# A change to a kernel

A Trainium2 kernel in Tile. Each change is traced through the code before it is run; then its result is given, and at the end why.

## The inputs

From the reference program:

~~~python
D_MODEL = 1024
BATCH = 1
SEQ = 512
DEPTH = 2
GRID_W = 64
CTX_LEN = 256
CHUNK = 128
A_GROUPS = 4
A_W = D_MODEL // 2
A_GROUP_DIM = A_W // A_GROUPS
B_HEAD_DIM = 64
B_W = D_MODEL // 2
B_HEADS = B_W // B_HEAD_DIM
WIN_H = 8
WIN_W = 16
MIX_IN = 2 * A_W + 3 * B_W
MIX_OUT = A_W + B_W
CONV_K = 31
CONV_W = D_MODEL
FFN = 4 * D_MODEL
N_EVEN = (DEPTH + 1) // 2
N_ODD = DEPTH // 2
EPS = 1e-6
NEG = -1e30
kernel_name = "hybrid_gmlp_natten_conformer_dit"
_drawn_inputs = setup_inputs
def setup_inputs(seed: int = 0) -> dict:
    key = jax.random.key(seed)
    ks = jax.random.split(key, 24)
    f32 = jnp.float32
    nrm = lambda k, shape, s: jax.random.normal(k, shape, f32) * s
    D = D_MODEL
    return {
        "x": nrm(ks[0], (BATCH, SEQ, D), 1.0),
        "c": nrm(ks[1], (BATCH, D), 1.0),
        "ctx": nrm(ks[2], (BATCH, CTX_LEN, D), 1.0),
        "c_ctx": nrm(ks[3], (D,), 1.0),
        "w_mod": nrm(ks[4], (DEPTH, D, 6 * D), 0.5 * D ** -0.5),
        "b_mod": nrm(ks[5], (DEPTH, 6 * D), 0.02),
        "norm_g": 1.0 + nrm(ks[6], (DEPTH, 2, D), 0.05),
        "w_in": nrm(ks[7], (N_EVEN, D, MIX_IN), D ** -0.5),
        "w_out": nrm(ks[8], (N_EVEN, MIX_OUT, D), MIX_OUT ** -0.5),
        "ln_v_g": 1.0 + nrm(ks[9], (N_EVEN, A_W), 0.05),
        "w_sp": nrm(ks[10], (N_EVEN, A_GROUPS, CHUNK, CHUNK), CHUNK ** -0.5),
        "b_sp": 1.0 + nrm(ks[11], (N_EVEN, A_GROUPS, CHUNK), 0.1),
        "rpb": nrm(ks[12], (N_EVEN, B_HEADS, 2 * WIN_H - 1, 2 * WIN_W - 1), 0.1),
        "w_pw1": nrm(ks[13], (N_ODD, D, 2 * CONV_W), D ** -0.5),
        "b_pw1": nrm(ks[14], (N_ODD, 2 * CONV_W), 0.02),
        "w_dw": nrm(ks[15], (N_ODD, CONV_K, CONV_W), CONV_K ** -0.5),
        "b_dw": nrm(ks[16], (N_ODD, CONV_W), 0.02),
        "ln_c_g": 1.0 + nrm(ks[17], (N_ODD, CONV_W), 0.05),
        "ln_c_b": nrm(ks[18], (N_ODD, CONV_W), 0.02),
        "w_pw2": nrm(ks[19], (N_ODD, CONV_W, D), CONV_W ** -0.5),
        "b_pw2": nrm(ks[20], (N_ODD, D), 0.02),
        "w_ff1": nrm(ks[21], (DEPTH, D, FFN), D ** -0.5),
        "w_ff2": nrm(ks[22], (DEPTH, FFN, D), FFN ** -0.5),
        "final_g": 1.0 + nrm(ks[23], (D,), 0.05),
    }
def setup_inputs(seed=0):
    import zlib
    import numpy as np
    out = dict(_drawn_inputs(seed))
    spreads = {}
    factors = {'ctx': 129.424,
     'ln_v_g': 7.194,
     'b_sp': 3.472,
     'rpb': 52.464,
     'b_pw1': 8.0,
     'b_dw': 8.0,
     'ln_c_g': 6.062,
     'ln_c_b': 28.23,
     'b_pw2': 8.0,
     'c_ctx': 8.0}
    for name, (base, spread) in spreads.items():
        noise = np.random.default_rng([zlib.crc32(name.encode()), seed]).standard_normal(out[name].shape)
        drawn = base * np.exp(spread * noise) if base else spread * noise
        out[name] = __import__('jax').numpy.asarray(drawn.astype(out[name].dtype))
    for name, factor in factors.items():
        out[name] = (out[name] * factor).astype(out[name].dtype)
    return out
~~~

## The kernel

This version passes the check below. Lines that stand in the diff are not repeated here, as marked.

~~~python
# ... lines 1 to 3 stand in the diff
import concourse.tile as tile
from concourse import mybir
from concourse._compat import with_exitstack
F32 = mybir.dt.float32
F32R = mybir.dt.float32r
AF = mybir.ActivationFunctionType
ALU = mybir.AluOpType
AX = mybir.AxisListType
P = 128
D = 1024
KC = D // P
T = 512
TC = 256
H = T // 2
EPS = 1e-6
NEG = -1e30
# ... lines 20 to 25 stand in the diff
V_LNV = V_FG + 8
V_BPW1 = V_LNV + 4
V_WDW = V_BPW1 + 16
V_BDW = V_WDW + 8 * CONV_K
V_LCG = V_BDW + 8
V_LCB = V_LCG + 8
V_BPW2 = V_LCB + 8
# ... lines 33 to 42 stand in the diff
@with_exitstack
def body(ctx: ExitStack, tc: tile.TileContext, I: dict, out: bass.AP):
    nc = tc.nc
    act, dve, pool, pe = nc.scalar, nc.vector, nc.gpsimd, nc.tensor
    cp = ctx.enter_context(tc.tile_pool(name="consts", bufs=1))
    wp = ctx.enter_context(tc.tile_pool(name="weights", bufs=1))
    bp = ctx.enter_context(tc.tile_pool(name="blocks", bufs=1))
    pp = ctx.enter_context(tc.tile_pool(name="psum", bufs=8, space=bass.MemoryType.PSUM))
    uid = [0]
    def nm(s):
        uid[0] += 1
        return f"{s}_{uid[0]}"
    def bank():
        return pp.tile([P, 512], F32, tag="ps", name=nm("ps"))
    def blk(dt=F32, s="b"):
        return bp.tile([P, 512], dt, tag="blk", name=nm(s), bufs=24)
    def slot(dt=F32, cols=512, s="b"):
        return bp.tile([P, cols], dt, tag="tmp", name=nm(s), bufs=6)
    def small(cols=8, s="sm"):
        return bp.tile([P, cols], F32, tag="small", name=nm(s), bufs=24)
    ma = ExitStack()
    mpa = ma.enter_context(tc.tile_pool(name="mixer_a", bufs=1))
    def aslot(dt=F32, s="a"):
# ... lines 66 to 71 stand in the diff
    for k in range(KC):
        if k < 2:
            w = wp.tile([P, 2048], F32, tag="raw", name=nm("raw"), bufs=2)
        else:
# ... lines 76 to 183 stand in the diff
        def add(self, src, t0, t1):
            if self.acc is None:
                self.acc = slot(s="acc")
                assert t0 == 0
                act.activation(self.acc[:, t0:t1], src, AF.Square)
                return
            sq = slot(cols=t1 - t0, s="sq")
            act.activation(sq, src, AF.Square)
            dve.tensor_tensor(self.acc[:, t0:t1], self.acc[:, t0:t1], sq, op=ALU.add)
        def rstd(self, t0, t1):
            ps = bank()[:, : t1 - t0]
            pe.matmul(ps, ones, self.acc[:, t0:t1], start=True, stop=True)
            sd = slot(cols=t1 - t0, s="sd")
            act.activation(sd, ps, AF.Sqrt, bias=epsc, scale=1.0 / D)
            r = slot(cols=t1 - t0, s="rstd")
            dve.reciprocal(r, sd)
            return r
    def gain(norm, s):
        t = small(8, "gs")
        dve.scalar_tensor_tensor(t, s, 1.0, vcol(V_NG, norm * 8, 8), op0=ALU.add, op1=ALU.mult)
        return t
    def modulated(src, k, r, gs, sh, hi, lo, t0, t1):
        t = slot(cols=t1 - t0, s="t")
        dve.scalar_tensor_tensor(t, src, gs[:, k : k + 1], r, op0=ALU.mult, op1=ALU.mult)
        act.activation(hi, t, AF.Identity, bias=sh[:, k : k + 1])
# ... lines 209 to 230 stand in the diff
        nc.sync.dma_start(t.rearrange("p (a b) -> p a b", b=TC), I["ctxT"][:, k : k + 2, :])
        ctile += [t[:, :TC], t[:, TC:]]
# ... lines 233 to 239 stand in the diff
    for k in range(KC):
        t = blk(F32R, "hc")
        hc.append((t[:, :TC], t[:, TC:]))
        modulated(ctile[k], k, rc, cgs, csh, hc[k][0], hc[k][1], 0, TC)
    def perm(t):
        return t.rearrange("p (b r c) -> p r b c", b=8, r=8)
    def tok(t):
        return t.rearrange("p (r b c) -> p r b c", b=8, r=8)
    q_s, k_s, kc_s, v_s = {}, {}, {}, {}
    def evac_qk(m, ps, t0, t1):
        kind, p_ = m
        if kind == "q":
            for e in range(2):
                t = aslot(s="qt")
                act.activation(perm(t), tok(ps), AF.Copy, scale=kon[:, C_HEAD + e : C_HEAD + e + 1])
                pr = (aslot(F32R, "qh"), aslot(F32R, "ql"))
                split(pr[0], pr[1], t, dve.tensor_copy)
                q_s[2 * p_ + e] = pr
        else:
            t = aslot(s="kt")
            act.copy(perm(t), tok(ps))
            pr = (mslot(F32R, "kh"), mslot(F32R, "kl"))
            split(pr[0], pr[1], t, dve.tensor_copy)
            k_s[p_] = pr
    def ctx_k(p_, w, c):
        ps = bank()[:, :TC]
        for k in range(KC):
            mm3(ps, (w[0][:, k, c : c + P], w[1][:, k, c : c + P]), hc[k], k == 0, k == KC - 1)
        t = mslot(F32R, "kc")
        act.copy(t[:, :TC], ps)
        dve.tensor_tensor(t[:, TC:], ps, t[:, :TC].bitcast(F32), op=ALU.subtract)
        kc_s[p_] = (t[:, :TC], t[:, TC:])
    def evac_v(m, ps, t0, t1):
        t = aslot(s="vt")
        act.copy(perm(t), tok(ps))
        v = mp.tile([P, 7, P], F32, tag="vtok", name=nm("vtok"), bufs=2)
        pa, pb = bank(), bank()
        for i in range(4):
            pe.transpose(pa[:, i * P : (i + 1) * P], t[:, i * P : (i + 1) * P], ident)
        for i in range(3):
            pe.transpose(pb[:, i * P : (i + 1) * P], t[:, i * P + 64 : (i + 1) * P + 64], ident)
        act.copy(v[:, 0:4, :].rearrange("p a b -> p (a b)"), pa)
        act.copy(v[:, 4:7, :].rearrange("p a b -> p (a b)"), pb[:, : 3 * P])
        v_s[m] = v
    vc = [mp.tile([P, 512], F32, tag="vc", name=f"vc{i}", bufs=2) for i in range(2)]
    def ctx_v(i, w):
        for n in range(2):
            ps = bank()[:, :256]
            for k in range(KC):
                hh, hl = hc[k][0][:, n * P : (n + 1) * P], hc[k][1][:, n * P : (n + 1) * P]
                pe.matmul(ps, hh, w[0][:, k, :], start=k == 0, stop=False)
# ... lines 291 to 296 stand in the diff
        for b in range(2):
            nc.sync.dma_start(
                rev[64 * b : 64 * b + 64, :265],
# ... lines 300 to 306 stand in the diff
                dve.tensor_tensor(
                    bt[:, kind, 128 * b : 128 * b + 128].rearrange("p (b r c) -> p b r c", r=8, c=8),
                    ps[:, o : o + 248].rearrange("p (r w) -> p r w", w=31)[:, :, :16].rearrange(
                        "p r (b c) -> p b r c", c=8),
# ... lines 311 to 322 stand in the diff
        sm, pts = {}, {}
        def scores(u):
            j, e = units[u]
            b0 = KSTART[j] // 8
            hd = 2 * p_ + e
            ps = bank()
            qh = tuple(q_s[hd][i][:, j * P : (j + 1) * P] for i in range(2))
            kk = tuple(k_s[p_][i][:, b0 * 64 : b0 * 64 + 256] for i in range(2))
            mm3(ps[:, :256], qh, kk, True, True)
# ... lines 332 to 341 stand in the diff
            dg = mp.tile([P, P], F32, tag="dg", name=nm("dg"), bufs=3)
            dve.tensor_scalar(dg, ident, st[:, 2:3], None, op0=ALU.mult)
            sm[u] = s, dg
        def turn(u):
            s, dg = sm.pop(u)
            pt = bank()
            for i in range(4):
                pe.matmul(pt[:, i * P : (i + 1) * P], s[:, i * P : (i + 1) * P], dg, start=True, stop=True)
            pts[u] = mp.tile([P, 512], F32, tag="pt", name=nm("pt"), bufs=3)
            (dve.tensor_copy if u % 2 else act.copy)(pts[u], pt)
        def weigh(u):
            j, e = units[u]
            b0 = KSTART[j] // 8
            hd = 2 * p_ + e
            ptt = pts.pop(u)
            i0 = b0 // 2 if b0 % 2 == 0 else 4 + b0 // 2
            lv = [v[:, i0 + i, e * 64 : e * 64 + 64] for i in range(2)]
            lv += [vc[n][:, hd * 64 : hd * 64 + 64] for n in range(2)]
            for i in range(4):
                pe.matmul(po[e * 64 : e * 64 + 64, j * P : (j + 1) * P], lv[i],
                          ptt[:, i * P : (i + 1) * P], start=i == 0, stop=i == 3)
# ... lines 363 to 368 stand in the diff
                weigh(u - 4)
            while fillers and done < (u + 1) * nf // 12:
                fillers.pop(0)()
                done += 1
# ... lines 373 to 383 stand in the diff
    for i in range(2):
        w = wtile(w_in[8 + i])
        gemm([(2 * i, w, 0), (2 * i + 1, w, P)], h, evac_v)
        ctx_v(i, w)
        fill(2)
    for p_ in (2, 3):
        def project(e, p_=p_):
            if e == 0:
                wqk[p_] = wtile(w_in[4 + p_])
            w = wqk[p_]
            if e < 2:
                gemm([(("q", "k")[e : e + 1] + (p_,), w, e * P)], h, evac_qk)
            else:
# ... lines 397 to 408 stand in the diff
            fill(1)
        w = wg[i]
        ps = bank()[:, :256]
        for k in range(KC):
            hh, hl = h[k][0][:, n * P : (n + 1) * P], h[k][1][:, n * P : (n + 1) * P]
# ... lines 414 to 441 stand in the diff
        if m % 2 == 0:
# ... lines 443 to 448 stand in the diff
        for n in range(4):
            pe.matmul(ps[:, n * P : (n + 1) * P], gn[n][:, g * P : (g + 1) * P], wsp[:, g, :],
                      start=True, stop=True)
        s = blk(s="sgate")
# ... lines 453 to 459 stand in the diff
        y[4 + p_] = pair(s="y")
        split(y[4 + p_][0], y[4 + p_][1], yb[p_])
    for g in range(4):
        y[g] = pair(s="y")
        split(y[g][0], y[g][1], ya[g])
    mix.close()
    ma.close()
    xp = ctx.enter_context(tc.tile_pool(name="stream", bufs=1))
    x = xp.tile([P, KC, T], F32, name="x")
    xs = [x[:, k, :] for k in range(KC)]
    nc.sync.dma_start(x, I["xT"])
    def residual(gate, ss):
        def evac(m, ps, t0, t1):
            dve.scalar_tensor_tensor(x[:, m, t0:t1], ps, gate[:, m : m + 1], x[:, m, t0:t1],
                                     op0=ALU.mult, op1=ALU.add)
# ... lines 475 to 482 stand in the diff
    ss = SumSq()
    finish_gemm([I["w_out"][i] for i in range(4)], y, residual(mods[(0, 2)], ss),
                ks=[4, 5, 6, 7, 0, 1, 2, 3])
    def mlp(l, h, filln):
        nonlocal ss
        ss = SumSq()
        gate = mods[(l, 5)]
        ff = ExitStack()
        fp = ff.enter_context(tc.tile_pool(name=f"hidden{l}", bufs=1))
        hid = {}
        def evac1(m, ps, t0, t1):
            g, i = m
            if (g, i) not in hid:
                hid[(g, i)] = tuple(fp.tile([P, T], F32R, tag="hid", name=nm("hid"), bufs=32) for _ in range(2))
            hi, lo = hid[(g, i)][0][:, t0:t1], hid[(g, i)][1][:, t0:t1]
            z = slot(cols=t1 - t0, s="z")
            act.activation(z, ps, AF.Relu)
            z2 = slot(cols=t1 - t0, s="z2")
            dve.tensor_tensor(z2, z, z, op=ALU.mult)
            split(hi, lo, z2)
        def ff1(g):
            i0 = 0
            if g == 0:
                w0, w1 = wtile(I["w_ff1"][l, 0]), wtile(I["w_ff1"][l, 1])
                gemm([((0, 0), w0, 0), ((0, 1), w0, P), ((0, 2), w1, 0), ((0, 3), w1, P)],
                     h, evac1, HALVES, together=True)
                i0 = 2
            for i in range(i0, 4):
                w = wtile(I["w_ff1"][l, 4 * g + i])
                gemm([((g, 2 * i), w, 0), ((g, 2 * i + 1), w, P)], h, evac1)
                fill(filln)
        def ff2(g):
            acts = [hid[(g, k)] for k in range(KC)]
            ev = residual(gate, ss if g == 3 else None)
            for i in range(4):
                w = wtile(I["w_ff2"][l, g, i])
                gemm([(2 * i, w, 0), (2 * i + 1, w, P)], acts, ev,
                     HALVES if g == 3 and i == 3 else FULL)
                fill(filln)
        for g in range(4):
            ff1(g)
            if g:
                ff2(g - 1)
        ff2(3)
        ff.close()
    h = make_h(ss, 1, 0, 3, 4, xs)
    mlp(0, h, 1)
    h = make_h(ss, 2, 1, 0, 1, xs)
    TP = T + 2 * PAD + 1
    conv = ExitStack()
# ... lines 533 to 603 stand in the diff
    bg = small(8, "bg")
    dve.tensor_tensor(bg, vcol(V_BPW2, 0, 8), g1, op=ALU.mult)
    def evac_pw2(m, ps, t0, t1):
        t = slot(cols=t1 - t0, s="pw2")
# ... lines 608 to 622 stand in the diff
    def cols(v):
        return v.reshape(-1, P).T
    def wt(w):
        k, n = w.shape
        return w.reshape(k // P, P, n // 256, 256).transpose(2, 1, 0, 3).reshape(n // 256, P, (k // P) * 256)
    a = {}
    a["xT"] = g["x"][0].reshape(T, KC, P).transpose(2, 1, 0)
    a["ctxT"] = g["ctx"][0].reshape(TC, KC, P).transpose(2, 1, 0)
    cc = np.zeros((P, KC, 32), f)
    cc[:, :, 0] = cols(g["c"][0])
    cc[:, :, 1] = cols(g["c_ctx"])
    a["cc"] = cc
    a["cB"] = np.broadcast_to(g["c"], (P, D))
    wm = g["w_mod"]
    a["wmA"] = wm[0][:, :2048].reshape(KC, P, 2048)
    rest = np.concatenate([wm[0][:, 2048:].T, wm[1].T], 0)
    a["wmB"] = rest.reshape(40, 2, P, D).transpose(0, 2, 1, 3).reshape(40, P, 2 * D)
    vec = [cols(g["b_mod"]), cols(g["norm_g"]), cols(g["final_g"]), cols(g["ln_v_g"]), cols(g["b_pw1"]),
           g["w_dw"][0].reshape(CONV_K, KC, P).transpose(2, 1, 0).reshape(P, KC * CONV_K),
           cols(g["b_dw"]), cols(g["ln_c_g"]), cols(g["ln_c_b"]), cols(g["b_pw2"])]
    a["vec"] = np.concatenate(vec, 1)
    kon = np.zeros((P, NC_), f)
    kon[:, C_ID : C_ID + P] = np.eye(P)
    kon[:, C_ANTI : C_ANTI + P] = np.eye(P)[::-1]
    c = (np.arange(P) // 64) * 8 + np.arange(P) % 8
    for kind, sh in enumerate((0, -8, -16)):
        key = np.arange(256)
        wrel = sh + (key // 64) * 8 + key % 8
        lo = c - 8
        if kind == 0:
            lo = np.maximum(lo, 0)
        if kind == 2:
            lo = np.minimum(lo, 0)
        ok = (wrel[None, :] >= lo[:, None]) & (wrel[None, :] < lo[:, None] + 16)
        kon[:, C_MASK + kind * 256 : C_MASK + (kind + 1) * 256] = np.where(ok, 0.0, NEG)
    kon[:64, C_HEAD] = 0.125
    kon[64:, C_HEAD + 1] = 0.125
    kon[:, C_TAP : C_TAP + 32] = np.tile(np.eye(32), (4, 1))
    a["kon"] = kon
    wd = np.pad(g["w_dw"][0], ((0, 1), (0, 0))).reshape(8, 4, KC, 4, 32)
    a["w_taps"] = wd.transpose(1, 4, 2, 3, 0).reshape(P, KC, 32)
    w = g["w_in"][0]
    qk = [np.concatenate([w[:, 1024 + i * P : 1024 + (i + 1) * P], w[:, 1536 + i * P : 1536 + (i + 1) * P]], 1)
          for i in range(4)]
    a["w_in"] = wt(np.concatenate([w[:, :1024]] + qk + [w[:, 2048:]], 1))
    a["w_out"] = wt(g["w_out"][0])
    w = g["w_pw1"][0]
    a["w_pw1"] = wt(w.reshape(D, 2, KC, P).transpose(0, 2, 1, 3).reshape(D, 2 * D))
    a["w_pw2"] = wt(g["w_pw2"][0])
    a["w_ff1"] = np.stack([wt(g["w_ff1"][l]) for l in range(2)])
    a["w_ff2"] = np.stack([np.stack([wt(g["w_ff2"][l][D * i : D * (i + 1)]) for i in range(4)]) for l in range(2)])
    a["w_spT"] = g["w_sp"][0].transpose(2, 0, 1)
    a["b_sp"] = g["b_sp"][0]
    a["rpb"] = np.pad(g["rpb"][0].reshape(-1), 16)
    return {k: np.ascontiguousarray(v) for k, v in a.items()}
def kernel(**inputs):
    import concourse.bacc as _bacc
    from concourse.bass_utils import run_bass_kernel_spmd as _run
    nc = _bacc.Bacc("TRN2", target_bir_lowering=False, num_devices=1)
    arrays, args = {}, {}
    for name, a in _layout(inputs).items():
        arrays[f"in_{name}_dram"] = a
        args[name] = nc.dram_tensor(f"in_{name}_dram", a.shape, mybir.dt.from_np(a.dtype), kind="ExternalInput").ap()
    out = nc.dram_tensor("out_0_dram", (P, KC, T), F32, kind="ExternalOutput").ap()
    with tile.TileContext(nc) as tc:
        body(tc, args, out)
    r = _run(nc, [arrays], core_ids=[0])
    got = r.results[0]["out_0_dram"]
    return np.ascontiguousarray(got.reshape(P, KC, T).transpose(2, 1, 0).reshape(1, T, D))
~~~

## The check

Each version is built for the chip and then run in the instruction-level simulator with its race detector on. The run must end, and the outputs must be finite and agree with the reference within bounds. A version can fail by a data race, a semaphore race, a deadlock, NaN or inf, wrong values, a read of memory that it has not written, or a refusal by the build. The simulator fills memory that was never written with NaN and refuses most reads of bytes that still belong to an earlier tile. Tile gives a tile its slot at its first write; tiles of one tag take their slots in the order in which the code first writes them, while other ready work may be reordered; a deadlock over slots is found when the kernel is built.

## Change 1, to the kernel above

~~~diff
--- before.py
+++ after.py
@@ -1,3 +1,4 @@
+import math
 from contextlib import ExitStack
 import numpy as np
 import concourse.bass as bass
@@ -20,6 +21,7 @@
 CONV_K = 31
 PAD = CONV_K // 2
 WPRIO = 600
+NDVE = 4
 V_BMOD = 0
 V_NG = V_BMOD + 96
 V_FG = V_NG + 32
@@ -33,10 +35,10 @@
 NV = V_BPW2 + 8
 C_ID = 0
 C_ANTI = C_ID + P
-C_MASK = C_ANTI + P
-C_HEAD = C_MASK + 3 * 256
+C_HEAD = C_ANTI + P
 C_TAP = C_HEAD + 2
-NC_ = C_TAP + 32
+C_MASK = C_TAP + 32
+NC_ = C_MASK + 3 * 256
 KSTART = [0, 8, 24, 32]
 KKIND = [0, 1, 1, 2]
 SHIFT = [0, -8, -8, -16]
@@ -66,6 +68,11 @@
         return mpa.tile([P, 512], dt, tag="ablk", name=nm(s), bufs=12)
     cc = cp.tile([P, KC, 32], F32, name="cc")
     nc.sync.dma_start(cc, I["cc"])
+    x0 = []
+    for k in range(KC):
+        t = aslot(s="x0")
+        x0.append(t)
+        nc.sync.dma_start(t, I["xT"][:, k, :])
     st = ExitStack()
     sp = st.enter_context(tc.tile_pool(name="start", bufs=1))
     wmA = []
@@ -76,108 +83,27 @@
             w = sp.tile([P, 2048], F32, name=f"wmA{k}")
         nc.sync.dma_start(w, I["wmA"][k])
         wmA.append(w)
-    x0 = []
-    for k in range(KC):
-        t = aslot(s="x0")
-        x0.append(t)
-        nc.sync.dma_start(t, I["xT"][:, k, :])
     vec = cp.tile([P, NV], F32, name="vec")
     nc.sync.dma_start(vec, I["vec"])
     kon = cp.tile([P, NC_], F32, name="kon")
-    nc.sync.dma_start(kon, I["kon"])
+    nc.sync.dma_start(kon[:, :C_MASK], I["kon"][:, :C_MASK])
     ident = kon[:, C_ID : C_ID + P]
     anti = kon[:, C_ANTI : C_ANTI + P]
     ones = cp.tile([P, P], F32, name="ones")
     dve.memset(ones, 1.0)
     epsc = cp.tile([P, 1], F32, name="epsc")
     dve.memset(epsc, EPS)
+    eps4 = cp.tile([P, 1], F32, name="eps4")
+    dve.memset(eps4, 4 * EPS)
     def vcol(base, i, n=1):
         return vec[:, base + i : base + i + n]
     def raw_tile(src):
         t = wp.tile([P, 2048], F32, tag="raw", name=nm("raw"), bufs=2)
         nc.sync.dma_start(t, src)
         return t
-    sc = cp.tile([P, KC, 32], F32, name="sc")
-    act.activation(sc, cc, AF.Silu)
-    mods = {}
-    pm = bank()
-    for k in range(KC):
-        w = wmA[k]
-        for g in range(4):
-            pe.matmul(pm[32 * g : 32 * g + 32, :], sc[:, k, :], w[:, g * 512 : (g + 1) * 512],
-                      start=k == 0, stop=k == KC - 1)
-    st.close()
-    ms = slot(s="ms")
-    act.copy(ms, pm)
-    pmt = bank()
-    for j in range(4):
-        pe.transpose(pmt[:, j * P : (j + 1) * P], ms[:, j * P : (j + 1) * P], ident)
-    modA = cp.tile([P, 2, 16], F32, name="modA")
-    for v in range(2):
-        dve.tensor_tensor(
-            modA[:, v, :].rearrange("p (g j) -> p g j", j=4),
-            pmt.rearrange("p (j g m) -> p m g j", g=4, m=32)[:, v],
-            vcol(V_BMOD, 0, 16).rearrange("p (g j) -> p g j", j=4),
-            op=ALU.add,
-        )
-    mods[(0, 0)], mods[(0, 1)] = modA[:, 0, 0:8], modA[:, 0, 8:16]
-    csh, cs = modA[:, 1, 0:8], modA[:, 1, 8:16]
-    cB = cp.tile([P, D], F32, name="cB")
-    nc.sync.dma_start(cB, I["cB"])
-    act.activation(cB, cB, AF.Silu)
-    gemv_queue = []
-    def add_gemv(l, q):
-        t = cp.tile([P, 8], F32, name=f"mod{l}{q}")
-        mods[(l, q)] = t
-        for i in range(4):
-            def go(i=i, t=t, l=l, q=q):
-                n0 = l * 48 + q * 8 + 2 * i
-                w = raw_tile(I["wmB"][(n0 - 16) // 2])
-                for e in range(2):
-                    wv = w[:, e * D : (e + 1) * D]
-                    dve.tensor_tensor_reduce(
-                        out=wv, in0=wv, in1=cB, scale=1.0, scalar=vcol(V_BMOD, n0 + e),
-                        op0=ALU.mult, op1=ALU.add, accum_out=t[:, 2 * i + e : 2 * i + e + 1])
-            gemv_queue.append(go)
-    for l, q in [(0, 2), (0, 3), (0, 4), (0, 5)] + [(1, q) for q in range(6)]:
-        add_gemv(l, q)
-    def fill(n=1):
-        for _ in range(n):
-            if gemv_queue:
-                gemv_queue.pop(0)()
-    def wtile(src):
-        with tc.high_priority(offset=WPRIO):
-            return wtile_(src)
-    def wtile_(src):
-        w = raw_tile(src)
-        hi = wp.tile([P, KC, 256], F32R, tag="whi", name=nm("whi"), bufs=2)
-        lo = wp.tile([P, KC, 256], F32R, tag="wlo", name=nm("wlo"), bufs=2)
-        wv = w.rearrange("p (k c) -> p k c", c=256)
-        act.copy(hi, wv)
-        dve.tensor_tensor(lo, wv, hi.bitcast(F32), op=ALU.subtract)
-        return hi, lo
-    def split(hi, lo, src, e=None):
-        (e or act.copy)(hi, src)
-        dve.tensor_tensor(lo, src, hi.bitcast(F32), op=ALU.subtract)
-    def mm3(ps, w, a, first, last):
-        pe.matmul(ps, w[0], a[0], start=first, stop=False)
-        pe.matmul(ps, w[1], a[0], start=False, stop=False)
-        pe.matmul(ps, w[0], a[1], start=False, stop=last)
     FULL = [(0, T)]
     HALVES = [(0, H), (H, T)]
-    def gemm(ws, acts, evac, ranges=FULL, ks=range(KC), together=False):
-        ks = list(ks)
-        for t0, t1 in ranges:
-            for grp in ([ws] if together else [[w] for w in ws]):
-                pss = [bank() for _ in grp]
-                for k in ks:
-                    for (m, w, c), ps in zip(grp, pss):
-                        mm3(ps[:, : t1 - t0],
-                            (w[0][:, k, c : c + P], w[1][:, k, c : c + P]),
-                            (acts[k][0][:, t0:t1], acts[k][1][:, t0:t1]),
-                            k == ks[0], k == ks[-1])
-                for (m, w, c), ps in zip(grp, pss):
-                    evac(m, ps[:, : t1 - t0], t0, t1)
+    mods = {}
     class SumSq:
         def __init__(self):
             self.acc = None
@@ -209,22 +135,107 @@
         dve.scalar_tensor_tensor(lo, t, sh[:, k : k + 1], hi.bitcast(F32), op0=ALU.add, op1=ALU.subtract)
     def pair(s="h"):
         return blk(F32R, s + "hi"), blk(F32R, s + "lo")
-    def make_h(ss, norm, l, qs, qc, xs):
+    def make_h(ss, norm, l, qs, qc, xs, rs=None):
         hs = [pair() for _ in range(KC)]
         gs = gain(norm, mods[(l, qc)])
-        for t0, t1 in HALVES:
-            r = ss.rstd(t0, t1)
+        for i, (t0, t1) in enumerate(HALVES):
+            r = rs[i] if rs else ss.rstd(t0, t1)
             for k in range(KC):
                 modulated(xs[k][:, t0:t1], k, r, gs, mods[(l, qs)],
                           hs[k][0][:, t0:t1], hs[k][1][:, t0:t1], t0, t1)
         return hs
+    sc = cp.tile([P, KC, 32], F32, name="sc")
+    act.activation(sc, cc, AF.Silu)
+    ss = SumSq()
+    for k in range(KC):
+        ss.add(x0[k], 0, T)
+    r0 = [ss.rstd(t0, t1) for t0, t1 in HALVES]
+    pm = bank()
+    for k in range(KC):
+        w = wmA[k]
+        for g in range(4):
+            pe.matmul(pm[32 * g : 32 * g + 32, :], sc[:, k, :], w[:, g * 512 : (g + 1) * 512],
+                      start=k == 0, stop=k == KC - 1)
+    st.close()
+    ms = slot(s="ms")
+    act.copy(ms, pm)
+    pmt = bank()
+    for j in range(4):
+        pe.transpose(pmt[:, j * P : (j + 1) * P], ms[:, j * P : (j + 1) * P], ident)
+    modA = cp.tile([P, 2, 16], F32, name="modA")
+    for v in range(2):
+        dve.tensor_tensor(
+            modA[:, v, :].rearrange("p (g j) -> p g j", j=4),
+            pmt.rearrange("p (j g m) -> p m g j", g=4, m=32)[:, v],
+            vcol(V_BMOD, 0, 16).rearrange("p (g j) -> p g j", j=4),
+            op=ALU.add,
+        )
+    mods[(0, 0)], mods[(0, 1)] = modA[:, 0, 0:8], modA[:, 0, 8:16]
+    csh, cs = modA[:, 1, 0:8], modA[:, 1, 8:16]
+    cB = cp.tile([P, D], F32, name="cB")
+    gemv_queue = []
+    def add_gemv(l, q):
+        t = cp.tile([P, 8], F32, name=f"mod{l}{q}")
+        mods[(l, q)] = t
+        for i in range(4):
+            def go(i=i, t=t, l=l, q=q):
+                n0 = l * 48 + q * 8 + 2 * i
+                w = raw_tile(I["wmB"][(n0 - 16) // 2])
+                for e in range(2):
+                    wv = w[:, e * D : (e + 1) * D]
+                    dve.tensor_tensor_reduce(
+                        out=wv, in0=wv, in1=cB, scale=1.0, scalar=vcol(V_BMOD, n0 + e),
+                        op0=ALU.mult, op1=ALU.add, accum_out=t[:, 2 * i + e : 2 * i + e + 1])
+            gemv_queue.append(go)
+    for l, q in [(0, 2), (0, 3), (0, 4), (0, 5)] + [(1, q) for q in range(6)]:
+        add_gemv(l, q)
+    def fill(n=1):
+        for _ in range(n):
+            if gemv_queue:
+                gemv_queue.pop(0)()
+    def wtile(src, first=False):
+        if first:
+            return wtile_(src)
+        with tc.high_priority(offset=WPRIO):
+            return wtile_(src)
+    def wtile_(src):
+        w = raw_tile(src)
+        hi = wp.tile([P, KC, 256], F32R, tag="whi", name=nm("whi"), bufs=2)
+        lo = wp.tile([P, KC, 256], F32R, tag="wlo", name=nm("wlo"), bufs=2)
+        wv = w.rearrange("p (k c) -> p k c", c=256)
+        act.copy(hi, wv)
+        dve.tensor_tensor(lo, wv, hi.bitcast(F32), op=ALU.subtract)
+        return hi, lo
+    def split(hi, lo, src, e=None):
+        (e or act.copy)(hi, src)
+        dve.tensor_tensor(lo, src, hi.bitcast(F32), op=ALU.subtract)
+    def mm3(ps, w, a, first, last):
+        pe.matmul(ps, w[0], a[0], start=first, stop=False)
+        pe.matmul(ps, w[1], a[0], start=False, stop=False)
+        pe.matmul(ps, w[0], a[1], start=False, stop=last)
+    def gemm(ws, acts, evac, ranges=FULL, ks=range(KC), together=False):
+        ks = list(ks)
+        for t0, t1 in ranges:
+            for grp in ([ws] if together else [[w] for w in ws]):
+                pss = [bank() for _ in grp]
+                for k in ks:
+                    for (m, w, c), ps in zip(grp, pss):
+                        mm3(ps[:, : t1 - t0],
+                            (w[0][:, k, c : c + P], w[1][:, k, c : c + P]),
+                            (acts[k][0][:, t0:t1], acts[k][1][:, t0:t1]),
+                            k == ks[0], k == ks[-1])
+                for (m, w, c), ps in zip(grp, pss):
+                    evac(m, ps[:, : t1 - t0], t0, t1)
     mix = ExitStack()
     mp = mix.enter_context(tc.tile_pool(name="mixer", bufs=1))
     def mslot(dt=F32, s="m"):
         return mp.tile([P, 512], dt, tag="mblk", name=nm(s), bufs=11)
-    ss = SumSq()
-    for k in range(KC):
-        ss.add(x0[k], 0, T)
+    w_in = I["w_in"]
+    wqk = {}
+    wqk[0], wqk[1] = wtile(w_in[4], True), wtile(w_in[5], True)
+    nc.sync.dma_start(kon[:, C_MASK:], I["kon"][:, C_MASK:])
+    nc.sync.dma_start(cB, I["cB"])
+    act.activation(cB, cB, AF.Silu)
     ctile = []
     for k in range(0, KC, 2):
         t = aslot(s="ctx")
@@ -233,7 +244,7 @@
     sc_ss = SumSq()
     for k in range(KC):
         sc_ss.add(ctile[k], 0, TC)
-    h = make_h(ss, 0, 0, 0, 1, x0)
+    h = make_h(ss, 0, 0, 0, 1, x0, r0)
     hc = []
     cgs = gain(0, cs)
     rc = sc_ss.rstd(0, TC)
@@ -291,6 +302,8 @@
                 pe.matmul(ps, hl, w[0][:, k, :], start=False, stop=False)
                 pe.matmul(ps, hh, w[1][:, k, :], start=False, stop=k == KC - 1)
             dve.tensor_copy(vc[n][:, i * 256 : (i + 1) * 256], ps)
+    biases = mp.tile([P, 13, 256], F32, name="biases")
+    pool.memset(biases[:, 12, :], 0.0)
     def head_bias(hd):
         rev = mp.tile([P, 272], F32, tag="rev", name=nm("rev"), bufs=2)
         src = I["rpb"]
@@ -300,7 +313,7 @@
                 bass.AP(src.tensor, src.offset + hd * 465 + 8 * b, [[31, 8], [1, 8], [1, 265]]))
         ps = bank()
         pe.matmul(ps[:, :265], anti, rev[:, :265], start=True, stop=True)
-        bt = mp.tile([P, 4, 256], F32, tag="bias", name=nm("bias"), bufs=2)
+        bt = biases[:, 3 * (hd % 4) : 3 * (hd % 4) + 3, :]
         for kind, sh in enumerate((0, -8, -16)):
             for b in range(2):
                 o = 16 + sh + 16 * b
@@ -311,12 +324,18 @@
                     kon[:, C_MASK + kind * 256 + 128 * b : C_MASK + kind * 256 + 128 * b + 128].rearrange(
                         "p (b r c) -> p b r c", r=8, c=8),
                     op=ALU.add)
-        pool.memset(bt[:, 3, :], 0.0)
-        return bt
     yb = {}
+    def gelu2(dst, ps, n):
+        t = slot(cols=n, s="gelu")
+        act.activation(t, ps, AF.Square, scale=math.sqrt(0.044715))
+        dve.scalar_tensor_tensor(t, t, 1.0, ps, op0=ALU.add, op1=ALU.mult)
+        act.activation(t, t, AF.Tanh, scale=math.sqrt(2.0 / math.pi))
+        dve.scalar_tensor_tensor(dst, t, 1.0, ps, op0=ALU.add, op1=ALU.mult)
     def attention(p_, fillers=()):
         fillers, nf, done = list(fillers), len(fillers), 0
-        bts = [head_bias(2 * p_ + e) for e in range(2)]
+        if p_ == 0:
+            head_bias(0)
+            head_bias(1)
         po = bank()
         v = v_s[p_]
         units = [(j, e) for j in range(4) for e in range(2)]
@@ -332,10 +351,10 @@
             mm3(ps[:, 256:], qh, kc_s[p_], True, True)
             s = mp.tile([P, 512], F32, tag="s", name=nm("s"), bufs=3)
             st = small(4, "st")
-            kind = KKIND[j]
+            kind = 3 * (hd % 4) + KKIND[j]
             dve.tensor_tensor_reduce(
                 out=s.rearrange("p (a b) -> p a b", b=256), in0=ps.rearrange("p (a b) -> p a b", b=256),
-                in1=bts[e][:, kind : 4 : 3 - kind, :], scale=-1.0, scalar=3e38,
+                in1=biases[:, kind : 13 : 12 - kind, :], scale=-1.0, scalar=3e38,
                 op0=ALU.add, op1=ALU.min, accum_out=st[:, 0:1])
             act.activation(s, s, AF.Exp, bias=st[:, 0:1], scale=-1.0, accum_out=st[:, 1:2])
             dve.reciprocal(st[:, 2:3], st[:, 1:2])
@@ -363,6 +382,8 @@
         for u in range(8 + 4):
             if u < 8:
                 scores(u)
+            if u in (2, 3) and p_ < 3:
+                head_bias(2 * p_ + u)
             if 0 <= u - 2 < 8:
                 turn(u - 2)
             if 0 <= u - 4 < 8:
@@ -373,11 +394,8 @@
         b = mslot(s="yb")
         act.copy(tok(b), perm(po))
         yb[p_] = b
-    w_in = I["w_in"]
-    wqk = {}
-    wqk[0], wqk[1] = wtile(w_in[4]), wtile(w_in[5])
     lst = [(("q", 0), wqk[0], 0), (("k", 0), wqk[0], P), (("q", 1), wqk[1], 0), (("k", 1), wqk[1], P)]
-    gemm(lst, h, evac_qk, HALVES and FULL, together=True)
+    gemm(lst, h, evac_qk, together=True)
     ctx_k(0, wqk[0], P)
     ctx_k(1, wqk[1], P)
     fill(2)
@@ -397,12 +415,13 @@
                 ctx_k(p_, w, P)
                 fill(2)
         attention(p_ - 2, [lambda e=e: project(e) for e in range(3)])
-    bsp = mp.tile([P, 4, P], F32, tag="bsp", name="bsp", bufs=1)
+    bsp = blk(s="bsp").rearrange("p (g q) -> p g q", q=P)
     nc.sync.dma_start(bsp, I["b_sp"].partition_broadcast(P))
-    wsp = mp.tile([P, 4, P], F32, tag="wsp", name="wsp", bufs=1)
+    wsp = blk(s="wsp").rearrange("p (g q) -> p g q", q=P)
     nc.sync.dma_start(wsp, I["w_spT"])
     gn = [blk(s="gn") for _ in range(4)]
     wg = {}
+    gmv = mp.tile([P, 4, 4, 2], F32, name="gmv")
     def gate_part(i, n):
         if n == 0:
             wg[i] = wtile(w_in[2 + i])
@@ -414,28 +433,28 @@
             pe.matmul(ps, hh, w[0][:, k, :], start=k == 0, stop=False)
             pe.matmul(ps, hl, w[0][:, k, :], start=False, stop=False)
             pe.matmul(ps, hh, w[1][:, k, :], start=False, stop=k == KC - 1)
-        gt = slot(cols=256, s="gt")
-        act.activation(gt, ps, AF.Gelu_apprx_tanh)
-        mv = small(4, "mv")
+        gt = gn[n][:, i * 256 : (i + 1) * 256]
+        gelu2(gt, ps, 256)
         for e in range(2):
             bs = small(6, "bs")
             dve.bn_stats(bs, gt[:, e * P : (e + 1) * P])
-            dve.bn_aggr(mv[:, 2 * e : 2 * e + 2], bs)
-        sd = small(2, "gsd")
-        act.activation(sd, mv[:, 1:4:2], AF.Sqrt, bias=epsc)
-        rs = small(2, "grs")
+            dve.bn_aggr(gmv[:, n, 2 * i + e, :], bs)
+    def gate_norm():
+        sd = mp.tile([P, 16], F32, name="gsd")
+        act.activation(sd, gmv[:, :, :, 1].rearrange("p a b -> p (a b)"), AF.Sqrt, bias=eps4)
+        rs = mp.tile([P, 16], F32, name="grs")
         dve.reciprocal(rs, sd)
-        for e in range(2):
-            g = 2 * i + e
-            dve.tensor_scalar(gn[n][:, g * P : (g + 1) * P], gt[:, e * P : (e + 1) * P],
-                              mv[:, 2 * e : 2 * e + 1], rs[:, e : e + 1],
-                              op0=ALU.subtract, op1=ALU.mult)
+        for n in range(4):
+            for g in range(4):
+                dve.tensor_scalar(gn[n][:, g * P : (g + 1) * P], gn[n][:, g * P : (g + 1) * P],
+                                  gmv[:, n, g, 0:1], rs[:, 4 * n + g : 4 * n + g + 1],
+                                  op0=ALU.subtract, op1=ALU.mult)
     attention(2, [lambda i=i, n=n: gate_part(i, n) for i in range(2) for n in range(4)])
     ya = {}
     u_s = {}
     def evac_u(m, ps, t0, t1):
         u = blk(s="u")
-        act.activation(u, ps, AF.Gelu_apprx_tanh)
+        gelu2(u, ps, T)
         u_s[m] = u
     wu = {}
     def u_part(m):
@@ -443,6 +462,7 @@
             wu[m // 2] = wtile(w_in[m // 2])
             fill(1)
         gemm([(m, wu[m // 2], (m % 2) * P)], h, evac_u)
+    gate_norm()
     attention(3, [lambda m=m: u_part(m) for m in range(4)])
     for g in range(4):
         ps = bank()
@@ -453,7 +473,7 @@
         dve.scalar_tensor_tensor(
             s.rearrange("p (n q) -> p n q", q=P), ps.rearrange("p (n q) -> p n q", q=P),
             vcol(V_LNV, g), bsp[:, g : g + 1, :].to_broadcast([P, 4, P]), op0=ALU.mult, op1=ALU.add)
-        dve.tensor_tensor(s, s, u_s[g], op=ALU.mult)
+        dve.scalar_tensor_tensor(s, s, 0.5, u_s[g], op0=ALU.mult, op1=ALU.mult)
         ya[g] = s
     y = {}
     for p_ in range(4):
@@ -475,8 +495,13 @@
             if ss is not None:
                 ss.add(x[:, m, t0:t1], t0, t1)
         return evac
-    def finish_gemm(srcs, acts, evac, ks=range(KC), filln=2):
-        for i, s in enumerate(srcs):
+    def finish_gemm(srcs, acts, evac, ks=range(KC), filln=2, start=False):
+        i0 = 0
+        if start:
+            w0, w1 = wtile(srcs[0]), wtile(srcs[1])
+            gemm([(0, w0, 0), (1, w0, P), (2, w1, 0), (3, w1, P)], acts, evac, HALVES, ks, together=True)
+            i0 = 2
+        for i, s in list(enumerate(srcs))[i0:]:
             w = wtile(s)
             gemm([(2 * i, w, 0), (2 * i + 1, w, P)], acts, evac, HALVES if i == 3 else FULL, ks)
             fill(filln)
@@ -533,71 +558,103 @@
     vp = conv.enter_context(tc.tile_pool(name="conv", bufs=1))
     wq = vp.tile([P, KC, 32], F32, name="wq")
     nc.sync.dma_start(wq, I["w_taps"])
-    zs = []
-    for c in range(KC):
+    zs, wds, y4s = [], {}, {}
+    lsum, lsq = vp.tile([P, T], F32, name="lsum"), vp.tile([P, T], F32, name="lsq")
+    m0 = vp.tile([P, T], F32, name="m0")
+    def glu(c):
         w = wtile(I["w_pw1"][c])
-        yt = vp.tile([P, TP], F32, tag="ypad", name=nm("ypad"), bufs=3)
+        yt = vp.tile([P, TP], F32, tag="ypad", name=nm("ypad"), bufs=6)
         pool.memset(yt[:, :PAD], 0.0)
         pool.memset(yt[:, PAD + T :], 0.0)
         got = {}
-        def evac_pw(m, ps, t0, t1):
-            if m == "g":
-                sg = slot(s="sg")
-                act.activation(sg, ps, AF.Sigmoid, bias=vcol(V_BPW1, 8 + c))
-                got["g"] = sg
-            else:
-                got["a"] = ps
-        gemm([("g", w, P), ("a", w, 0)], h, evac_pw, together=c < 1)
-        dve.scalar_tensor_tensor(yt[:, PAD : PAD + T], got["a"], vcol(V_BPW1, c), got["g"],
-                                 op0=ALU.add, op1=ALU.mult)
+        def evac(m, ps, t0, t1):
+            got[m] = ps
+        gemm([("g", w, P), ("a", w, 0)], h, evac, together=c < 1)
+        with tc.high_priority(offset=WPRIO):
+            sg = slot(s="sg")
+            act.activation(sg, got["g"], AF.Sigmoid, bias=vcol(V_BPW1, 8 + c))
+            dve.scalar_tensor_tensor(yt[:, PAD : PAD + T], got["a"], vcol(V_BPW1, c), sg,
+                                     op0=ALU.add, op1=ALU.mult)
+            if c >= NDVE:
+                for g in range(4):
+                    y4 = vp.tile([P, T + 28], F32, tag="y4", name=nm("y4"), bufs=8)
+                    for u in range(4):
+                        nc.sync.dma_start(y4[32 * u : 32 * u + 32], yt[32 * g : 32 * g + 32, u : u + T + 28])
+                    y4s[c, g] = y4
+        return yt
+    def taps_dve(c, yt):
         z = vp.tile([P, T], F32, name=nm("zc"), tag="zc", bufs=8)
-        if c < 4:
-            dve.tensor_scalar(z, yt[:, 0:T], vcol(V_WDW, c * CONV_K), vcol(V_BDW, c),
-                              op0=ALU.mult, op1=ALU.add)
-            for k in range(1, CONV_K):
-                dve.scalar_tensor_tensor(z, yt[:, k : k + T], vcol(V_WDW, c * CONV_K + k), z,
-                                         op0=ALU.mult, op1=ALU.add)
-        else:
-            wd = vp.tile([P, 32, 32], F32, tag="wd", name=nm("wd"), bufs=2)
-            pool.tensor_tensor(
-                wd, kon[:, C_TAP : C_TAP + 32].unsqueeze(1).to_broadcast([P, 32, 32]),
-                wq[:, c].unsqueeze(2).to_broadcast([P, 32, 32]), op=ALU.mult)
-            ps = bank()
-            y4s = []
-            for g in range(4):
-                y4 = vp.tile([P, T + 28], F32, tag="y4", name=nm("y4"), bufs=8)
-                for u in range(4):
-                    nc.sync.dma_start(y4[32 * u : 32 * u + 32], yt[32 * g : 32 * g + 32, u : u + T + 28])
-                y4s.append(y4)
+        dve.tensor_scalar(z, yt[:, 0:T], vcol(V_WDW, c * CONV_K), vcol(V_BDW, c),
+                          op0=ALU.mult, op1=ALU.add)
+        for k in range(1, CONV_K):
+            dve.scalar_tensor_tensor(z, yt[:, k : k + T], vcol(V_WDW, c * CONV_K + k), z,
+                                     op0=ALU.mult, op1=ALU.add)
+        return z
+    def taps_pe(c):
+        z = vp.tile([P, T], F32, name=nm("zc"), tag="zc", bufs=8)
+        wd = vp.tile([P, 32, 32], F32, tag="wd", name=nm("wd"), bufs=2)
+        pool.tensor_tensor(
+            wd, kon[:, C_TAP : C_TAP + 32].unsqueeze(1).to_broadcast([P, 32, 32]),
+            wq[:, c].unsqueeze(2).to_broadcast([P, 32, 32]), op=ALU.mult)
+        for t0, t1 in (HALVES if c == KC - 1 else FULL):
+            ps = bank()[:, : t1 - t0]
             for k in range(8):
                 for g in range(4):
-                    pe.matmul(ps[32 * g : 32 * g + 32, :], wd[:, g * 8 + k, :], y4s[g][:, 4 * k : 4 * k + T],
-                              start=k == 0, stop=k == 7)
-            act.activation(z, ps, AF.Identity, bias=vcol(V_BDW, c))
-        zs.append(z)
-        fill(1)
-    fill(100)
-    def colsum(parts_):
-        ps = bank()
-        for i, t in enumerate(parts_):
-            pe.matmul(ps, ones, t, start=i == 0, stop=i == len(parts_) - 1)
-        return ps
-    sa = slot(s="sum")
-    dve.tensor_tensor(sa, zs[0], zs[1], op=ALU.add)
-    for k in range(2, KC):
-        dve.tensor_tensor(sa, sa, zs[k], op=ALU.add)
-    mean = slot(s="mean")
-    act.activation(mean, colsum([sa]), AF.Copy, scale=1.0 / D)
-    lss = SumSq()
-    for k in range(KC):
-        dve.tensor_tensor(zs[k], zs[k], mean, op=ALU.subtract)
-        lss.add(zs[k], 0, T)
-    r = lss.rstd(0, T)
+                    pe.matmul(ps[32 * g : 32 * g + 32, :], wd[:, g * 8 + k, :],
+                              y4s[c, g][:, 4 * k + t0 : 4 * k + t1], start=k == 0, stop=k == 7)
+            act.activation(z[:, t0:t1], ps, AF.Identity, bias=vcol(V_BDW, c))
+        return z
+    def colsum(ps, t):
+        pe.matmul(ps, ones, t, start=True, stop=True)
+    def take(c, e, ranges=FULL):
+        z = zs[c]
+        for t0, t1 in ranges:
+            e.tensor_tensor(z[:, t0:t1], z[:, t0:t1], m0[:, t0:t1], op=ALU.subtract)
+            if c == 0:
+                e.tensor_copy(lsum[:, t0:t1], z[:, t0:t1])
+                act.activation(lsq[:, t0:t1], z[:, t0:t1], AF.Square)
+            else:
+                e.tensor_tensor(lsum[:, t0:t1], lsum[:, t0:t1], z[:, t0:t1], op=ALU.add)
+                sq = slot(cols=t1 - t0, s="sq")
+                act.activation(sq, z[:, t0:t1], AF.Square)
+                e.tensor_tensor(lsq[:, t0:t1], lsq[:, t0:t1], sq, op=ALU.add)
+    zs = {}
+    for c in range(KC):
+        yt = glu(c)
+        if c < NDVE:
+            zs[c] = taps_dve(c, yt)
+        if c == 3:
+            pool.tensor_tensor(m0, zs[0], zs[1], op=ALU.add)
+            ps = bank()
+            colsum(ps, m0)
+            act.activation(m0, ps, AF.Copy, scale=1.0 / 256.0)
+        if c >= 3:
+            take(c - 3, pool)
+        if c - 2 >= NDVE:
+            zs[c - 2] = taps_pe(c - 2)
+    for c in range(KC - 2, KC):
+        zs[c] = taps_pe(c)
+    for c in range(KC - 3, KC):
+        take(c, dve, HALVES if c == KC - 1 else FULL)
     ch = [pair(s="ch") for _ in range(KC)]
-    for k in range(KC):
-        dve.tensor_tensor(zs[k], zs[k], r, op=ALU.mult)
-        act.activation(zs[k], zs[k], AF.Silu, scale=vcol(V_LCG, k), bias=vcol(V_LCB, k))
-        split(ch[k][0], ch[k][1], zs[k])
+    for t0, t1 in HALVES:
+        n = t1 - t0
+        p1, p2 = bank()[:, :n], bank()[:, :n]
+        colsum(p1, lsum[:, t0:t1])
+        colsum(p2, lsq[:, t0:t1])
+        mu, m2 = slot(cols=n, s="mu"), slot(cols=n, s="m2")
+        act.activation(mu, p1, AF.Copy, scale=1.0 / D)
+        act.activation(m2, mu, AF.Square)
+        dve.scalar_tensor_tensor(m2, p2, 1.0 / D, m2, op0=ALU.mult, op1=ALU.subtract)
+        act.activation(m2, m2, AF.Sqrt, bias=epsc)
+        r = slot(cols=n, s="r")
+        dve.reciprocal(r, m2)
+        for k in range(KC):
+            z = zs[k][:, t0:t1]
+            (pool if k % 2 else dve).tensor_tensor(z, z, mu, op=ALU.subtract)
+            dve.tensor_tensor(z, z, r, op=ALU.mult)
+            act.activation(z, z, AF.Silu, scale=vcol(V_LCG, k), bias=vcol(V_LCB, k))
+            split(ch[k][0][:, t0:t1], ch[k][1][:, t0:t1], z)
     conv.close()
     ss = SumSq()
     g1 = mods[(1, 2)]
@@ -608,15 +665,16 @@
         act.activation(t, ps, AF.Identity, scale=g1[:, m : m + 1], bias=bg[:, m : m + 1])
         dve.tensor_tensor(x[:, m, t0:t1], x[:, m, t0:t1], t, op=ALU.add)
         ss.add(x[:, m, t0:t1], t0, t1)
-    finish_gemm([I["w_pw2"][i] for i in range(4)], ch, evac_pw2)
+    finish_gemm([I["w_pw2"][i] for i in range(4)], ch, evac_pw2, start=True)
     h = make_h(ss, 3, 1, 3, 4, xs)
     mlp(1, h, 0)
     for t0, t1 in HALVES:
         r = ss.rstd(t0, t1)
+        o = wp.tile([P, KC, H], F32, tag="raw", name=nm("o"), bufs=2)
         for k in range(KC):
-            o = slot(cols=t1 - t0, s="o")
-            dve.scalar_tensor_tensor(o, x[:, k, t0:t1], vcol(V_FG, k), r, op0=ALU.mult, op1=ALU.mult)
-            nc.sync.dma_start(out[:, k, t0:t1], o)
+            dve.scalar_tensor_tensor(o[:, k, :], x[:, k, t0:t1], vcol(V_FG, k), r, op0=ALU.mult, op1=ALU.mult)
+            if k % 4 == 3:
+                nc.sync.dma_start(out[:, k - 3 : k + 1, t0:t1], o[:, k - 3 : k + 1, :])
 def _layout(inp):
     g = {k: np.asarray(v) for k, v in inp.items()}
     f = np.float32
~~~

### Trace

1. Hunks in diff order.
 - `import math`, `NDVE = 4`; C_MASK moves to the end of kon.
 - x0 loads move before wmA; kon's mask part and cB load later; eps4 is new.
 - SumSq/make_h move earlier; r0 is computed early; `wtile(..., first)`.
 - One `biases` tile [P,13,256] replaces tag "bias"; head_bias is called inside attention.
 - gelu2 replaces the Gelu activation; gn is filled in place, with gmv and gate_norm; bsp and wsp go to tag "blk".
 - finish_gemm gains `start`.
 - The conv section is rebuilt: glu, taps_dve, taps_pe, take; ypad has 6 buffers, y4 has 8; `fill` is removed there.
 - pw2 uses `start=True`; the output is staged through tag "raw".

2. kon: C_TAP + 32 = C_MASK, so `kon[:, :C_MASK]` holds ident, anti, head scales and taps. The rest arrives by `kon[:, C_MASK:]`, issued before head_bias reads the mask. `_layout` uses the same names. Every column has its writer.

3. Do removed fills leave a mod unwritten? The queue holds 10*4 = 40 items. Fills: 2 after ctx_k, 4 in the v loop, 4 in project, 2 in gate_part, 2 in u_part make 14; w_out adds 8, giving 22. mlp(0) offers 14 + 16 = 30. (0,2) to (0,5) are the first 16 items, and 22 precede mlp(0). All 40 are gone before conv. cB's activation precedes the first fill. Closed.

4. biases: `kind : 13 : 12 - kind`. kind 0 gives rows 0, 12; kind 5 gives 5, 12; kind 11 gives 11, 12. Row 12 is the pool memset in SBUF. Attention p_ writes heads 2p_+2 and 2p_+3, whose hd%4 differs from the heads in use. Head 4 reuses head 0's rows after attention 0's reads, which Tile tracks. Index and order hold.

5. SBUF total, mixer phase, 32-byte padding.
 - consts: 1024+1760+4256+512+32+32+1024+128+4096+320 = 13184.
 - weights 49152; blocks 49152+12288+768 = 62208; mixer_a 24576.
 - mixer: 22528+7168+4096+2176+13312+6144+1536+6144+128+64+64 = 63360.
 - Sum 212480 against 208 KiB = 212992, the usable size the Trainium skill's SBUF page gives approximately. It fits by a few hundred bytes.
 - conv: 124544 + 16384 + 62208 = 203136. It fits.

6. blk has 24 slots. h takes 16, bsp and wsp 2, gn 4, so u0 and u1 fill it. Does u2 deadlock? u2 waits for h, whose last readers are the m=3 matmuls. Those need wu[1], h and a bank; between m=2 and m=3 only one turn bank and short-lived scratch intervene, and po holds one bank of 8. The m=3 matmuls do not read u2, so they run, h is released and u2 proceeds. No cycle.

7. y4 has 8 buffers: c=4 and c=5 fill them. The DMAs of c=6 wait for taps_pe(4), written later in code. taps_pe(4) needs y4(4), a wd slot, a bank and zc, none of which depend on y4(6); zc has 8 slots for 8 tiles. c=7 against taps_pe(5) has the same shape. ypad(6) needs one free ypad slot, and the end of taps_dve(0) is enough to give one. Other ready work may pass the blocked DMAs, so this closes.

8. gelu2: t = 0.044715x², then (t+1)x, Tanh with sqrt(2/pi), then (tanh+1)x = 2·gelu. The LayerNorm on the doubled value uses 4·EPS, and u's factor 2 is met by 0.5. gate_norm runs after all eight gate parts: at u=11, 12*8//12 = 8. Values agree.

9. Conv norm: m0 is the sum over 256 channels divided by 256. take(0) comes at c=3 after m0; take(4) at c=7 after zs[4] at c=6; 5, 6, 7 follow the last taps. take(0) writes lsum and lsq whole by plain copies, so the later adds read written bytes. Variance is E[z²] − mu² on shifted z, so cancellation is small. Pool operands z, m0, lsum, sq and mu are SBUF. Closed.

10. finish_gemm with `start=True`. The call is `gemm([(0,...),(1,...),(2,...),(3,...)], acts, evac, HALVES, ks, together=True)`. The range loop is outermost: trip one is (0,256), evac for m = 0..3; trip two is (256,512), evac for m = 0..3. evac_pw2 ends with `ss.add(x[:, m, t0:t1], t0, t1)` on the fresh `ss = SumSq()` made after conv.close().
 - First call, m=0, (0,256): acc is None, `self.acc = slot(s="acc")`, and `act.activation(self.acc[:, t0:t1], src, AF.Square)` writes columns 0:256 only. `assert t0 == 0` holds.
 - m = 1..3, (0,256): columns 0:256 are accumulated.
 - m = 0, (256,512): acc is no longer None, so `dve.tensor_tensor(self.acc[:, t0:t1], self.acc[:, t0:t1], sq, op=ALU.add)` reads acc[:, 256:512].

11. Does any line write acc[:, 256:512] before that? `slot` only takes a "tmp" tile with no memset. The None branch is the sole plain write and ran for 0:256. `add` is not altered by the diff; the moved `__init__` only sets acc to None. In the former order w_pw2's i=0 ran FULL, so the first add wrote 0:512. The other SumSq users start FULL: x0 with (0,T), w_out without start, ff2(3) with i=0 FULL. Only ctx starts with (0,TC), and it reads only (0,TC). So the pw2 second half adds onto bytes this tile never wrote; the slot last belonged to another "tmp" tile.

12. Remaining place: the output tile o in tag raw is written k by k, with a DMA after k=3 and k=7 over exactly four written rows; this closes.

13. Ranking: the read of acc[:, 256:512] is certain on every schedule, since no other write covers it. It comes before any output comparison. The slot and space questions closed. Forecast: the simulator refuses the read of unwritten bytes, or bytes of an earlier tile, in the first second-half add of the pw2 stage.

Verdict before the run: it reads memory that it has not written, or goes out of bounds (chance of passing: 3 in 100).

### Result

The version read memory that it had not written, or went out of bounds.

~~~text
RuntimeError: Attempt to read data for sbuf tensor acc_1087_6625 (id: 889) accessed memory that's potentially conflicting with
  - sg_1029_6194 (line 62, id: 843)
~~~

## Trying a fix

Steps 10 and 11 found this: `acc_1087_6625` (id 889) is the pw2 accumulator whose columns 256:512 are added to before any write. `sg_1029_6194` (id 843) is the earlier 512-column "tmp" tile from `glu`. The first add of each range must be a plain write.

~~~diff
--- before.py
+++ after.py
@@ -108,8 +108,11 @@
         def __init__(self):
             self.acc = None
+            self.top = 0
         def add(self, src, t0, t1):
             if self.acc is None:
                 self.acc = slot(s="acc")
-                assert t0 == 0
+            if t1 > self.top:
+                assert t0 == self.top
+                self.top = t1
                 act.activation(self.acc[:, t0:t1], src, AF.Square)
                 return
~~~

In pw2, `top` goes from 0 to 256 to 512, so m=0 writes each half plainly and every later m adds. Users that start with `(0, T)` set `top` to 512 at once, and ctx stops at 256, so their instructions stay the same. No tile or byte is added. The remaining risk is a later fault in the last MLP or the output staging, or wrong values from the rebuilt norms, hidden until now. Chance of passing: 90 in 100.

The patched version passed the check.

The run confirms that a plain write on each half in pw2 is enough and that no later fault which this check can find lay hidden; the patched version was not run on a chip. The patch cures the fault and gives up no overlap and no part of the change, since `start=True` stays. It sits in `add`, so it also covers any other `SumSq` user that starts with halves in order. The code shows no further place to mend.

## Why change 1 failed

The rule is that a tile's first write covers only the columns it names, so an accumulator that adds in place needs a plain write on each column range. `if self.acc is None:` asks whether the tile exists, not whether the range was written.

The message does not name the reading instruction; that it is the add at m = 0 on the second half is likely.

A chip would be harmed too, by the code: the add would fold old slot bytes into columns 256:512, and `rstd` would feed that sum to the norm (not run).

The earlier kernel was protected because its `finish_gemm` ran the first weight tile over `FULL`.

The trace in hindsight. Steps 10 and 11 decided it, and both hold. Step 5's total leans on a usable size that the skill page gives as approximate; the patched version built and ran to its end, so the space and slot doubts of steps 5 to 7 are settled for this check. Its outputs agreed with the reference, which bears out the values of steps 8 and 9 within the bounds. Step 9 is wrong in one detail: `take(0)` fills `lsum` by a copy but `lsq` by a Square activation; both are whole plain writes, so its conclusion stands.

To carry over. When a change splits the first pass over an accumulator into column ranges, check that every range gets a plain write before its first add, and not only the range that creates the tile.
